# A change to a kernel

A Trainium2 kernel in Tile. Each change is traced through the code before it is run; then its result is given, and at the end why.

## The inputs

From the reference program:

~~~python
D_MODEL = 2048
BATCH = 1
SEQ = 256
DEPTH = 1
GRID_W = 64
CTX_LEN = 256
RET_HEADS = 8
RET_DK = 128
RET_DV = 128
RET_CHUNK = 128
RET_W = RET_HEADS * RET_DV
MLA_HEADS = 8
MLA_Q_LORA = 512
MLA_KV_LORA = 256
MLA_NOPE = 128
MLA_ROPE = 64
MLA_DV = 128
MLA_W = MLA_HEADS * MLA_DV
Q_BLOCK = 128
MIX_W = RET_W + MLA_W
IN_SIZES = (RET_HEADS * RET_DK, RET_HEADS * RET_DK, RET_W, RET_W, MLA_Q_LORA, MLA_KV_LORA, MLA_ROPE)
IN_W = sum(IN_SIZES)
N_GROUPS = 4
EXPERTS_PER_GROUP = 8
TOP_K = 2
D_EXPERT = 512
ROPE_BASE = 10000.0
EPS = 1e-6
DEEPNORM_ALPHA = (2.0 * DEPTH) ** 0.25
DEEPNORM_BETA = (8.0 * DEPTH) ** -0.25
F32 = jnp.float32
kernel_name = 'hybrid_retention_mla_hmoe_diffusion_block'
~~~

The reference program's inputs, by name, type and shape:

~~~text
x: float32 [1, 256, 2048]
c: float32 [1, 2048]
ctx: float32 [1, 256, 2048]
c_ctx: float32 [2048]
w_ada: float32 [1, 2048, 12288]
b_ada: float32 [1, 12288]
w_in: float32 [1, 2048, 4928]
ret_decay: float32 [1, 2, 8]
ret_gn_w: float32 [1, 1024]
mla_q_norm: float32 [1, 512]
mla_kv_norm: float32 [1, 256]
w_uq: float32 [1, 512, 1536]
w_ukv: float32 [1, 256, 2048]
w_o: float32 [1, 2048, 2048]
ln1_w: float32 [1, 2048]
ln1_b: float32 [1, 2048]
router_group_w: float32 [1, 2048, 4]
router_group_b: float32 [1, 4]
router_expert_w: float32 [1, 4, 2048, 8]
router_expert_b: float32 [1, 4, 8]
expert_w_gate: float32 [1, 4, 8, 2048, 512]
expert_w_up: float32 [1, 4, 8, 2048, 512]
expert_w_down: float32 [1, 4, 8, 512, 2048]
ln2_w: float32 [1, 2048]
ln2_b: float32 [1, 2048]
~~~

## The kernel

This version passes the check below. Parts that the changes do not touch are left out, as marked.

~~~python
import math
from contextlib import ExitStack
import numpy as np
import concourse.bass as bass
import concourse.tile as tile
from concourse import mybir
from concourse.bass import ds
from concourse._compat import with_exitstack
F32 = mybir.dt.float32
F32R = mybir.dt.float32r
I32 = mybir.dt.int32
U32 = mybir.dt.uint32
AF = mybir.ActivationFunctionType
OP = mybir.AluOpType
AX = mybir.AxisListType
PSUM = bass.MemoryType.PSUM
D = 2048
S = 256
KB = D // 128
H = 8
E = 32
CAP = 64
LOOKAHEAD = 14
EARLY = (7, 14)
LAT = 8
CUT = 1536
EPS = 1e-6
ALPHA = 2.0 ** 0.25
KSCALE = 128.0 ** -0.5
ASCALE = 192.0 ** -0.5
STAGES = [(0, 1), (1, 1), (2, 2), (4, 4), (8, 4), (12, 4)]
ADA_V = [[0] * 10, [0] * 10, [0] * 5, [1] * 10, [1] * 10, [2] * 4 + [1] * 6]
ADA_V_MLA = 2
ADA_G_WO = 1
ADA_PER = {1: 16, 2: 8, 3: 4, 4: 4}
NBW = [512] * 9 + [320]
NBC = [512 * i for i in range(10)]
CTX_NB = (2, 3, 4, 5, 9)
def win_chunks(si):
    nk = STAGES[si][1]
    if si == len(STAGES) - 1:
        order = [2, 3, 4, 5, 0, 1, 9, 8, 6, 7]
    else:
        order = [0, 1, 6, 7, 8, 2, 3, 4, 5, 9]
    per = max(1, 4 // nk)
    return [order[i:i + per] for i in range(0, 10, per)]
_C = {}
# ... lines 48 to 52 left out
CW = _C["cq"][0]
CR = _o
_C["rf"], _C["rb"], _C["xr"] = (_o, 384), (_o + 384, 384), (_o + 768, 512)
CT = _o + 1280
_W = {}
# ... lines 58 to 61 left out
SW = _o
def const_table():
    t = np.zeros((128, CT), np.float32)
    def put(name, a):
        o, w = _C[name]
        t[:, o:o + w] = np.asarray(a, np.float32).reshape(128, w)
# ... lines 68 to 81 left out
    rows, cols = np.repeat(np.arange(4), 64), np.tile(np.arange(64), 4)
    def rope(half):
        inv = np.float32(10000.0) ** (-np.arange(0, half, 2, dtype=np.float32) / np.float32(half))
        ang = np.stack([pos.astype(np.float32)[:, None] * inv[None] for pos in (rows, cols)], 1)
        ang = ang.reshape(2, 128, -1).transpose(1, 0, 2).astype(np.float64)
        return np.cos(ang), np.sin(ang)
# ... lines 88 to 99 left out
def tile_kernel(ctx: ExitStack, tc, a, out):
    nc = tc.nc
    V, A, T, G, SP = nc.vector, nc.scalar, nc.tensor, nc.gpsimd, nc.sync
    cst = ctx.enter_context(tc.tile_pool(name="cst", bufs=1))
    st = ctx.enter_context(tc.tile_pool(name="st", bufs=4))
    sa = ctx.enter_context(tc.tile_pool(name="sa", bufs=2))
    ps = ctx.enter_context(tc.tile_pool(name="ps", bufs=1, space=PSUM))
    def bank(tag, bufs):
        return ps.tile([128, 512], F32, name="p" + tag, tag=tag, bufs=bufs)
    def bankA():
        return bank("A", 5)
    def bankT():
        return bank("T", 2)
    def stream(src, width=2048, pool=None):
        t = (pool or st).tile([128, 2048], F32, name="st", tag="st")
        SP.dma_start(t[:, :width], src)
        return t
    def dram2(ap, offset, rows, width):
        return bass.AP(tensor=ap.tensor, offset=ap.offset + offset, ap=[[width, rows], [1, width]])
    def bcast(ap, offset, width):
        return bass.AP(tensor=ap.tensor, offset=ap.offset + offset, ap=[[0, 128], [1, width]])
    sm = cst.tile([128, SW], F32)
    SP.dma_start(sm, a["small"])
    ct = cst.tile([128, CW], F32)
    SP.dma_start(ct, a["consts"][:, :CW])
    rot = {}
    def C(name):
        o, w = _C[name]
        return ct[:, o:o + w] if o < CW else rot["t"][:, o - CW:o - CW + w]
    def W(name):
        o, w = _W[name]
        return sm[:, o:o + w]
    ident = C("ident")
    def transpose(dst, src):
        T.transpose(dst, src, ident)
    c2 = cst.tile([128, KB, 2], F32)
    A.activation(c2, W("cT").rearrange("p (k s) -> p k s", s=2), AF.Silu)
    ones = cst.tile([128, 128], F32)
    G.memset(ones, 1.0)
    eps = cst.tile([128, 1], F32)
    G.memset(eps, EPS)
    def affine(eng, hp, mean, rstd, wt, b, nbias):
        if eng is V:
            V.scalar_tensor_tensor(hp, hp, mean, wt, op0=OP.subtract, op1=OP.mult)
            V.scalar_tensor_tensor(hp, hp, rstd, b, op0=OP.mult, op1=OP.add)
        else:
            A.activation(hp, hp, AF.Identity, bias=nbias, scale=rstd)
            G.tensor_tensor(hp, hp, wt, op=OP.mult)
            G.tensor_tensor(hp, hp, b, op=OP.add)
    def rstd_of(dst, var):
        A.activation(dst, var, AF.Sqrt, bias=eps)
        V.reciprocal(dst, dst)
    def plain_norm(pool, src, dst, n=4, name="bn"):
        stats = pool.tile([128, n, 6], F32, name=name + "s", bufs=2)
        for j in range(n):
            V.bn_stats(stats[:, j], src[:, 512 * j:512 * j + 512])
        mv = pool.tile([128, 2], F32, name=name + "m", bufs=2)
        V.bn_aggr(mv, stats.rearrange("p n s -> p (n s)"))
        rs = pool.tile([128, 1], F32, name=name + "r", bufs=2)
        rstd_of(rs, mv[:, 1:2])
        V.tensor_scalar(dst, src, mv[:, 0:1], rs, op0=OP.subtract, op1=OP.mult)
    right = ExitStack()
    whl = right.enter_context(tc.tile_pool(name="whl", bufs=2, side="right"))
    accp = right.enter_context(tc.tile_pool(name="accp", bufs=1, side="right"))
    accs = {}
    modt = cst.tile([128, 2, KB], F32)
    ada_v = [(m, k) for m in (3, 4, 2) for k in range(KB)]
    ada_g = [(5, k) for k in range(KB)]
    def ada_finish(m):
        acc = accs[m]
        if m in (3, 4):
            p = bankT()
            for k in range(KB):
                T.matmul(p[:, k:k + 1], acc[:, 128 * k:128 * k + 128], ones[:, 0:1], start=True, stop=True)
            if m == 4:
                V.tensor_scalar(modt[:, 1], p[:, :KB], 1.0, None, op0=OP.add)
            else:
                V.tensor_copy(modt[:, 0], p[:, :KB])
        else:
            for j in range(4):
                p = bankT()
                T.matmul(p, ones, acc[:, 512 * j:512 * j + 512], start=True, stop=True)
                A.copy(acc[:, 512 * j:512 * j + 512], p)
    def ada_steps(nv, ng):
        for todo, n in ((ada_v, nv), (ada_g, ng)):
            for _ in range(min(n, len(todo))):
                ada_step(*todo.pop(0))
    def ada_step(m, k):
        if k == 0:
            accs[m] = (cst if m in (4, 5) else accp).tile([128, D], F32, name="ada_acc")
            G.memset(accs[m], 0.0)
            G.dma_start(accs[m][0:1, :], a["b25"][m - 2:m - 1, :])
        w = stream(dram2(a["ada25"], ((m - 2) * KB + k) * 128 * D, 128, D), pool=sa)
        for j in range(2):
            sl = slice(1024 * j, 1024 * j + 1024)
            V.scalar_tensor_tensor(accs[m][:, sl], w[:, sl], c2[:, k, 0:1], accs[m][:, sl],
                                   op0=OP.mult, op1=OP.add)
        if k == KB - 1 and m in (3, 4):
            ada_finish(m)
    pB = ExitStack()
    prjM = pB.enter_context(tc.tile_pool(name="prjM", bufs=1))
    pR = ExitStack()
    prjR = pR.enter_context(tc.tile_pool(name="prjR", bufs=1))
    rot["t"] = prjM.tile([128, CR - CW], F32, name="rot")
    cqall = prjM.tile([128, 1024], F32, name="cqall")
    kvall = prjM.tile([128, 1536], F32, name="kvall")
    pl = {n: prjR.tile([128, 2, 1024], F32, name="l" + n) for n in ("q", "k", "v", "g")}
    pc = {n: prjR.tile([128, 2, 1024], F32, name="c" + n) for n in ("k", "v")}
# ... lines 208 to 210 left out
    NB_TO = [("q", 0), ("q", 512), ("k", 0), ("k", 512), ("v", 0), ("v", 512), ("g", 0), ("g", 512),
             ("cq", 0), ("kv", 0)]
    def hi_lo(hi, lo, src, eng=None):
        A.copy(hi, src)
        (eng or V).tensor_tensor(lo, src, hi, op=OP.subtract)
    def split_w(w, nk, width):
        hi = whl.tile([128, 2, 512], F32R, name="whi")
        lo = whl.tile([128, 2, 512], F32R, name="wlo")
        hi_lo(hi[:, :nk, :width], lo[:, :nk, :width], w)
        return hi, lo
    def split4(w):
        hl = [whl.tile([128, 2, 512], F32R, name=n).rearrange("p a (b c) -> p (a b) c", b=2) for n in ("whi", "wlo")]
        hi_lo(*hl, w, G)
        return hl
    def matmul3(p, l, rr, first=True, last=True):
        T.matmul(p, l[0], rr[0], start=first, stop=False)
        T.matmul(p, l[0], rr[1], start=False, stop=False)
        T.matmul(p, l[1], rr[0], start=False, stop=last)
    rts = ExitStack()
    R = {}
    def rope(buf, t, cn, sn, heads, half, tmp, eng=None, name=None):
# ... lines 232 to 240 left out
        if name:
            tm = [tmp.tile([128, 512], F32, name=name, bufs=4) for i in range(2)]
        else:
            tm = [tmp.tile([128, 256], F32, name=f"rp{i}{'p' if e is G else ''}", bufs=1) for i in range(2)]
# ... lines 245 to 251 left out
    def ret_setup():
        rt = rts.enter_context(tc.tile_pool(name="rt", bufs=2))
        rfb = rt.tile([128, 1280], F32, name="rfb", bufs=1)
        SP.dma_start(rfb, a["consts"][:, CR:])
        dec = rt.tile([128, 16], F32, name="r_dec", bufs=1)
        SP.dma_start(dec, bcast(a["decay"], 0, 16))
        lg = rt.tile([128, 16], F32, name="r_lg", bufs=1)
        u = rt.tile([128, 16], F32, name="r_u", bufs=1)
        w2 = rt.tile([128, 16], F32, name="r_w2", bufs=1)
        z = rt.tile([128, 16], F32, name="r_z", bufs=1)
        V.tensor_scalar(z, dec, -1.0, None, op0=OP.mult)
        V.tensor_tensor(z, z, dec, op=OP.min)
        A.activation(u, z, AF.Exp)
        V.tensor_scalar(z, u, 2.0, None, op0=OP.add)
        V.reciprocal(z, z)
        V.tensor_tensor(u, u, z, op=OP.mult)
        V.tensor_tensor(w2, u, u, op=OP.mult)
# ... lines 269 to 272 left out
        V.tensor_tensor(z, z, u, op=OP.mult)
        V.tensor_scalar(lg, dec, 0.0, None, op0=OP.min)
        V.scalar_tensor_tensor(lg, z, -2.0, lg, op0=OP.mult, op1=OP.add)
        ze = rt.tile([128, 2, 16], F32, name="ze", bufs=1)
# ... lines 277 to 281 left out
        V.tensor_scalar(ze, ze, KSCALE, None, op0=OP.mult)
        R.update(rt=rt, rfb=rfb, lg=lg, ze=ze, Dt={}, xq={},
                 stat=rt.tile([128, 2, H, 6], F32, name="stat", bufs=1),
                 mv=rt.tile([128, 2, H, 2], F32, name="mv", bufs=1))
    def ret_tables(h):
        rt, lg, rfb = R["rt"], R["lg"], R["rfb"]
        Dt = rt.tile([128, 384], F32, name="Dt")
        Eb = rt.tile([128, 384], F32, name="Eb", bufs=1)
        A.activation(Dt, rfb[:, 0:384], AF.Exp, scale=lg[:, h:h + 1])
        A.activation(Eb, rfb[:, 384:768], AF.Exp, scale=lg[:, 8 + h:9 + h])
        G.tensor_tensor(Dt, Dt, Eb, op=OP.mult)
        G.tensor_tensor(Dt[:, 128:256], Dt[:, 128:256], ident, op=OP.add)
        xq = rt.tile([128, 2, 256], F32, name="xq")
        for d in range(2):
            A.activation(xq[:, d], rfb[:, 768 + 256 * d:1024 + 256 * d], AF.Exp, scale=lg[:, 8 * d + h:8 * d + h + 1])
        R["Dt"][h], R["xq"][h] = Dt, xq
    def ret_head(h):
# ... lines 299 to 301 left out
        hs = slice(128 * h, 128 * h + 128)
        pS = bankA()
        for t in range(2):
            vz = rt.tile([128, 256], F32, name="vz")
# ... lines 306 to 309 left out
        Ssb = rt.tile([128, 256], F32, name="Ssb")
# ... lines 311 to 314 left out
        qk = rt.tile([128, 512], F32, name="qk")
# ... lines 316 to 322 left out
        AM = rt.tile([128, 2, 256], F32, name="AM")
# ... lines 324 to 336 left out
    def ret_norm(h0):
        rt, mv = R["rt"], R["mv"]
        y = pl["q"]
        rs = rt.tile([128, 2, 4], F32, name="rs")
        rstd_of(rs, mv[:, :, h0:h0 + 4, 1])
        nm = rt.tile([128, 2, 4], F32, name="nm")
        V.scalar_tensor_tensor(nm, mv[:, :, h0:h0 + 4, 0], -1.0, rs, op0=OP.mult, op1=OP.mult)
        for t in range(2):
            for h in range(h0, h0 + 4):
                hs = slice(128 * h, 128 * h + 128)
                A.activation(y[:, t, hs], y[:, t, hs], AF.Identity, bias=nm[:, t, h - h0:h - h0 + 1],
                             scale=rs[:, t, h - h0:h - h0 + 1])
    def ret_out(h0):
        y = pl["q"]
        cs = slice(128 * h0, 128 * h0 + 512)
# ... lines 352 to 364 left out
    def mla_latents():
# ... lines 366 to 374 left out
        ss = R["rt"].tile([128, 2, 8], F32, name="ss", bufs=1)
        for i, (src, width, _, _, _) in enumerate(tasks):
            if i % 2 == 0 or i < 2:
                sqb = xhp.tile([128, 512], F32R, name="xhi" if i % 4 else "xlo").bitcast(F32)
# ... lines 379 to 383 left out
        for i, (src, width, _, _, _) in enumerate(tasks):
            V.tensor_scalar(sqs[i], src, ss[:, 1, i:i + 1], None, op0=OP.mult)
        kp2 = xhp.tile([128, 512], F32, name="row", bufs=1).rearrange("p (t n) -> p t n", t=4)
# ... lines 387 to 389 left out
        for i, (_, width, c0, dstT, wn) in enumerate(tasks):
# ... lines 391 to 402 left out
    xhp = xhs.enter_context(tc.tile_pool(name="xh", bufs=6, side="right"))
    xns = ExitStack()
    xnp = xns.enter_context(tc.tile_pool(name="xn", bufs=1))
    csil = xnp.tile([128, KB, 32], F32)
    G.memset(csil, 0.0)
    V.tensor_copy(csil[:, :, 0:2], c2)
    bsel = xnp.tile([128, KB, 4], F32)
# ... lines 410 to 413 left out
    xn = xnp.tile([128, 4, D], F32)
    def rows_in(name):
        for t in range(2):
            tt = t + 2 * (name == "ctx")
            SP.dma_start(xn[:, tt], a[name][128 * t:128 * t + 128, :])
            plain_norm(xnp, xn[:, tt], xn[:, tt])
    rows_in("x")
    modc = xnp.tile([128, KB, 4], F32)
    def gemv_plan(si):
        k0, nk = STAGES[si]
        w = nk * 128
        per = ADA_PER[nk]
# ... lines 426 to 429 left out
        def piece(j, m):
            def go():
                if "p" not in box:
                    box["p"] = bank("G", 1)
                p = box["p"]
                c = stream(dram2(a["ada01"], base + (m * nch + j) * 128 * per * w, 128, per * w), per * w)
                for kk in range(per):
                    k = j * per + kk
                    g = 2 * m + (k % 2)
                    T.matmul(p[32 * g:32 * g + 32, :w], csil[:, k], c[:, kk * w:kk * w + w],
                             start=(k < 2), stop=(k >= KB - 2))
            return go
        def last():
            row = xhp.tile([128, 512], F32, name="row", bufs=1)
            A.copy(row[:, :w], box["p"][:, :w])
            q = bank("G", 1)
            for j in range(nk):
                T.matmul(q[:, 4 * j:4 * j + 4], row[:, 128 * j:128 * j + 128], C("sel"),
                         start=True, stop=True)
            V.tensor_tensor(modc[:, k0:k0 + nk].rearrange("p k s -> p (k s)"), q[:, :4 * nk],
                            bsel[:, k0:k0 + nk].rearrange("p k s -> p (k s)"), op=OP.add)
# ... lines 451 to 454 left out
    XH = {}
    def xhat(k, s):
        if k not in XH:
            XH[k] = (xhp.tile([128, 512], F32R, name="xhi"), xhp.tile([128, 512], F32R, name="xlo"))
        hi, lo = XH[k]
        p = bankT()
        for t in range(2):
            transpose(p[:, 128 * t:128 * t + 128], xn[:, 2 * s + t, 128 * k:128 * k + 128])
        full = xhp.tile([128, 256], F32, name="xf", bufs=2)
        sl = slice(256 * s, 256 * s + 256)
        A.activation(full, p[:, :256], AF.Identity, bias=modc[:, k, s:s + 1], scale=modc[:, k, 2 + s:3 + s])
        A.copy(hi[:, sl], full)
        V.tensor_tensor(lo[:, sl], full, hi[:, sl], op=OP.subtract)
# ... lines 468 to 542 left out
    mixp = right.enter_context(tc.tile_pool(name="mixp", bufs=1, side="right"))
    mix = []
    def mix_half():
        hl = [mixp.tile([128, H, S], F32R, name=f"mix{len(mix)}{j}") for j in range(2)]
        mix.append(hl)
        return hl
# ... lines 549 to 555 left out
    mixp = right.enter_context(tc.tile_pool(name="mixa", bufs=1, side="right"))
    ahi, alo = mix_half()
    with tc.tile_pool(name="ml", bufs=1) as ml, tc.tile_pool(name="ml2", bufs=2) as ml2:
        cqT, kvT, kpT = mla["cqT"], mla["kvT"], mla["kpT"]
        wq = stream(dram2(a["wuq"], 2 * 128 * D, 128, D)).rearrange("p (k n) -> p k n", k=4)
        qr = ml2.tile([128, 4, S], F32, name="PT").rearrange("p (t a) n -> p t (a n)", t=2)
# ... lines 562 to 567 left out
        cq = [ml.tile([128, 4, S], F32R, name=f"cq{j}") for j in range(2)]
        kv = [ml.tile([128, 2, 512], F32R, name=f"kv{j}") for j in range(2)]
        kr = [ml.tile([128, 512], F32R, name=f"kr{j}") for j in range(3)]
# ... lines 571 to 574 left out
        for rows, none, t in ((up_, dn, kr[1]), (dn, up_, kr[2])):
            V.tensor_tensor(t[rows], kpT[rows], kr[0][rows], op=OP.subtract)
            V.tensor_tensor(t[none], kr[0][none], kr[0][none], op=OP.subtract)
        qa = ml.tile([128, H, S], F32R)
# ... lines 579 to 588 left out
        UP = {}
        def up(g):
# ... lines 591 to 596 left out
            kn = [ml2.tile([128, 2, 512], F32R, name=f"kn{j}") for j in range(2)]
            vn = ml2.tile([128, 4, 256], F32, name="vn")
            qn = [ml2.tile([128, 2, S], F32R, name=f"qn{j}") for j in range(2)]
# ... lines 600 to 618 left out
        PP = {}
        def scores(hd, t):
# ... lines 621 to 627 left out
            sc = ml2.tile([128, 4], F32, name="sc", bufs=4)
            V.tensor_reduce(sc[:, 0:1], p, axis=AX.X, op=OP.max)
            V.tensor_scalar(sc[:, 1:2], sc[:, 0:1], -ASCALE, None, op0=OP.mult)
            P = ml2.tile([128, 512], F32, name="P", bufs=4)
# ... lines 632 to 635 left out
        def flip(hd):
            PT = ml2.tile([128, 4, S], F32, name="PT")
            for t in range(2):
                P = PP.pop((hd, t))
                pt = bankT()
                for j in range(4):
                    transpose(pt[:, 128 * j:128 * j + 128], P[:, 128 * j:128 * j + 128])
                A.copy(PT[:, :, 128 * t:128 * t + 128], pt.rearrange("p (j q) -> p j q", j=4))
            return PT
        def attend(hd, PT):
            vn = UP[hd // 2][1]
            h = hd % 2
            p = bankA()
            for j in range(4):
                T.matmul(p[:, :S], vn[:, j, 128 * h:128 * h + 128], PT[:, j], start=(j == 0), stop=(j == 3))
            hi_lo(ahi[:, hd], alo[:, hd], p[:, :S])
        up(0)
        for hd in range(H):
            scores(hd, 0)
            if hd:
                PT = flip(hd - 1)
# ... lines 657 to 662 left out
        attend(H - 1, flip(H - 1))
    pB.close()
    ada_steps(48, 0)
    ring = ctx.enter_context(tc.tile_pool(name="ring", bufs=9))
    late = ctx.enter_context(tc.tile_pool(name="late", bufs=1))
    h = late.tile([128, 2, D], F32)
    for t in range(2):
        SP.dma_start(h[:, t], a["x"][128 * t:128 * t + 128, :])
    mod2 = accs[2]
    hs = late.tile([128, 2, 6], F32)
    rk = late.tile([128, 2, E], F32)
    gt = late.tile([128, 2, E], F32)
    flag = late.tile([128, 1], I32)
    wrm = late.tile([128, KB, 40], F32)
    SP.dma_start(wrm.rearrange("p k n -> p (k n)"), a["wr"])
    rc = late.tile([128, 4, 40], F32)
    rcp = bank("G", 1)
    def wide(v):
        return v[:, :, None].to_broadcast([128, KB, 40])
    def router_consts():
        x = sa.tile([128, 2048], F32, name="st", tag="st")
        pr = [x[:, 640 * i:640 * i + 640].rearrange("p (k n) -> p k n", k=KB) for i in range(3)]
        bias = x[:, 1920:1960]
# ... lines 686 to 694 left out
        return bias
    def router_consts_sum(bias):
        p = bankT()
        T.matmul(p[:, 0:160], ones, rc.rearrange("p i n -> p (i n)"), start=True, stop=True)
        V.tensor_tensor(rc[:, 0], p[:, 0:40], bias, op=OP.add)
        V.memset(rc[:, 0, 4:8], -3.0e38)
        V.tensor_copy(rc[:, 1:4].rearrange("p i n -> p (i n)"), p[:, 40:160])
    def router_part(n, half):
        slot = max(n - half, 0)
        tq = mod2[:, 512 * slot:512 * slot + 512].rearrange("p (k n) -> p k n", k=2)
        p = bankT()
        for j in range(2):
            k = 4 * n + 2 * half + j
            for t in range(2):
                transpose(p[:, 256 * j + 128 * t:256 * j + 128 * t + 128], h[:, t, 128 * k:128 * k + 128])
        (A.copy if half else V.tensor_copy)(tq, p.rearrange("p (k n) -> p k n", k=2))
        for j in range(2):
            k = 4 * n + 2 * half + j
            T.matmul(rcp[:40, :S], wrm[:, k], tq[:, j], start=(k == 0), stop=(k == KB - 1))
    L = late.tile([128, 2, 40], F32)
    with tc.tile_pool(name="wo", bufs=1) as wo:
        st1 = wo.tile([128, 2, 4, 6], F32)
# ... lines 717 to 749 left out
        for half in range(2):
            router_part(3, half)
        for t in range(2):
# ... lines 753 to 755 left out
            V.tensor_tensor(hs[:, t, 3:4], hs[:, t, 2:3], hs[:, t, 1:2], op=OP.mult)
        def first_norm(t, c0, c1, eng):
            affine(eng, h[:, t, c0:c1], hs[:, t, 0:1], hs[:, t, 1:2], lnw[:, c0:c1], lnb[:, c0:c1], hs[:, t, 3:4])
        for t in range(2):
            first_norm(t, CUT, D, G)
        first_norm(0, 0, CUT, V)
        lT = st.tile([128, 2048], F32, name="st", tag="st")
# ... lines 763 to 766 left out
        for t in range(2):
            V.scalar_tensor_tensor(L[:, t], rc[:, 3], hs[:, t, 2:3], pL[:, 64 * t:64 * t + 40], op0=OP.mult, op1=OP.add)
            V.scalar_tensor_tensor(L[:, t], L[:, t], hs[:, t, 1:2], rc[:, 2], op0=OP.mult, op1=OP.add)
            V.tensor_scalar(hs[:, t, 2:3], L[:, t, 4:5], -1.0 / D, None, op0=OP.mult)
            V.scalar_tensor_tensor(L[:, t], rc[:, 1], hs[:, t, 2:3], L[:, t], op0=OP.mult, op1=OP.add)
        first_norm(1, 0, CUT, V)
    right.close()
    mod5 = accs[5]
    nnp = ctx.enter_context(tc.tile_pool(name="nnp", bufs=1, side="right"))
    nn = nnp.tile([128, 2, D], F32)
    ro = ctx.enter_context(tc.tile_pool(name="ro", bufs=1))
    for t in range(2):
        for j, (c0, c1) in enumerate(((CUT, D), (0, CUT))):
            A.activation(nn[:, t, c0:c1], h[:, t, c0:c1], AF.Square, bias=hs[:, t, 2:3],
                         accum_out=hs[:, t, 4 + j:5 + j])
        V.tensor_tensor(hs[:, t, 4:5], hs[:, t, 4:5], hs[:, t, 5:6], op=OP.add)
        A.activation(hs[:, t, 4:5], hs[:, t, 4:5], AF.Sqrt, bias=eps, scale=1.0 / D)
        V.reciprocal(hs[:, t, 4:5], hs[:, t, 4:5])
        V.tensor_tensor(hs[:, t, 5:6], hs[:, t, 2:3], hs[:, t, 4:5], op=OP.mult)
        V.scalar_tensor_tensor(L[:, t], L[:, t], hs[:, t, 4:5], rc[:, 0], op0=OP.mult, op1=OP.add)
        if t:
            A.activation(nn[:, t], h[:, t], AF.Identity, bias=hs[:, t, 5:6], scale=hs[:, t, 4:5])
        else:
            G.tensor_scalar(nn[:, t], h[:, t], hs[:, t, 4:5], hs[:, t, 5:6], op0=OP.mult, op1=OP.add)
    def tl(shape, name, dt=F32):
        return ro.tile([128, 2] + shape, dt, name=name)
    iota = C("iota")
    gm, gi, gf = tl([8], "gm"), tl([8], "gi", U32), tl([8], "gf")
    em, ei, ef = tl([8], "em"), tl([8], "ei", U32), tl([8], "ef")
# ... lines 796 to 816 left out
    def router_weights():
        w = tl([4], "w")
        ge = tl([4], "gex")
        for t in range(2):
            V.tensor_scalar(w[:, t, 2:3], gm[:, t, 0:1], -1.0, None, op0=OP.mult)
            A.activation(ge[:, t], L[:, t, 0:4], AF.Exp, bias=w[:, t, 2:3], accum_out=w[:, t, 3:4])
        V.tensor_tensor(w[:, :, 1:2], em[:, :, 1:2], em[:, :, 0:1], op=OP.subtract)
        A.activation(w[:, :, 1:2], w[:, :, 1:2], AF.Exp)
        V.tensor_scalar(w[:, :, 0:1], w[:, :, 1:2], 1.0, None, op0=OP.add)
        V.tensor_tensor(w[:, :, 0:1], w[:, :, 0:1], w[:, :, 3:4], op=OP.mult)
        V.reciprocal(w[:, :, 0:1], w[:, :, 0:1])
        V.tensor_tensor(w[:, :, 1:2], w[:, :, 1:2], w[:, :, 0:1], op=OP.mult)
        for t in range(2):
            V.tensor_scalar(gt[:, t], iota[:, 0:E], ef[:, t, 1:2], w[:, t, 1:2], op0=OP.is_equal, op1=OP.mult)
            V.scalar_tensor_tensor(gt[:, t], o1[:, t], w[:, t, 0:1], gt[:, t], op0=OP.mult, op1=OP.add)
        for t in range(2):
            A.activation(h[:, t], h[:, t], AF.Copy, scale=ALPHA)
        p = bankA()
        for t in range(2):
            T.matmul(p[:, 0:32], ones, sel[:, t], start=(t == 0), stop=(t == 1))
        cm = ro.tile([128, 1], F32)
        V.tensor_reduce(cm, p[:, 0:32], axis=AX.X, op=OP.max)
        V.tensor_copy(flag, cm)
    mo = ctx.enter_context(tc.tile_pool(name="mo", bufs=2))
    last = (E - 2) * 12
    order = [i for i in range(last + 8) if i not in EARLY] + list(range(last + 12, last + 20))
    for n in range(4):
        order += [last + 8 + n, last + 20 + n]
    fetched, early = {}, {}
    def expert_chunk(i):
        if i in early:
            return early.pop(i)
        pos = order.index(i)
        while len(fetched) <= min(pos + LOOKAHEAD, len(order) - 1):
            j = len(fetched)
            pool = (st, sa, ring)[(j % 15 >= 4) + (j % 15 >= 6)]
            fetched[order[j]] = stream(dram2(a["wexp"], order[j] * 128 * D, 128, D), pool=pool)
        return fetched[i]
    def early_chunks():
        for i, name in zip(EARLY, ("Dm", "xg")):
            t = mo.tile([128, D], F32, name=name, **({"bufs": 1} if name == "Dm" else {}))
            SP.dma_start(t, dram2(a["wexp"], i * 128 * D, 128, D))
            early[i] = t
    def gather_some(xg, k4, oh, width):
        p = bankT()
        for j in range(4):
            for t in range(2):
                T.matmul(p[:, 128 * j:128 * j + width], nn[:, t, 128 * (k4 + j):128 * (k4 + j) + 128],
                         oh[:, t, :width], start=(t == 0), stop=(t == 1))
        for j in range(4):
            k = k4 + j
            src = p[:, 128 * j:128 * j + width]
            if j % 2:
                A.activation(xg[:, k, :width], src, AF.Identity, bias=modt[:, 0, k:k + 1],
                             scale=modt[:, 1, k:k + 1])
            else:
                V.tensor_scalar(xg[:, k, :width], src, modt[:, 1, k:k + 1], modt[:, 0, k:k + 1],
                                op0=OP.mult, op1=OP.add)
    def new_xg():
        return mo.tile([128, D], F32, name="xg").rearrange("p (k n) -> p k n", k=KB)
    def gate_up(xg, c0, src, before=None):
        pg = bankA()
        for kc in range(8):
            if before is not None:
                before(kc)
            c = src(kc).rearrange("p (k n) -> p k n", k=2)
            for kk in range(2):
                k = 2 * kc + kk
                for cg in range(2):
                    T.matmul(pg[64 * cg:64 * cg + 64], xg[:, k, c0:c0 + 64], c[:, kk, 512 * cg:512 * cg + 512],
                             start=(k == 0), stop=(k == KB - 1))
        hid = mo.tile([128, 256], F32, name="hid")
        A.activation(hid, pg[:, :256], AF.Silu)
        V.tensor_tensor(hid, pg[:, 256:512], hid, op=OP.mult)
        pt = bankT()
        for j in range(2):
            transpose(pt[:, 128 * j:128 * j + 128], hid[:, 128 * j:128 * j + 128])
        hT = mo.tile([128, 2, 128], F32, name="hT")
        A.copy(hT.rearrange("p j s -> p (j s)"), pt[:, :256])
        return hT
    def down(hT, src, Dm, half, n):
        rows = slice(64 * half, 64 * half + 64)
        c = src(8 + n).rearrange("p (f n) -> p f n", f=4)
        pd = bankA()
        for f in range(4):
            for cg in range(2):
                T.matmul(pd[64 * cg:64 * cg + 64, :256], hT[:, f % 2, 64 * (f // 2):64 * (f // 2) + 64],
                         c[:, f, 256 * cg:256 * cg + 256], start=(f == 0), stop=(f == 3))
        for cg in range(2):
            sl = slice(512 * n + 256 * cg, 512 * n + 256 * cg + 256)
            V.tensor_tensor(Dm[rows, sl], pd[64 * cg:64 * cg + 64, :256], mod5[rows, sl], op=OP.mult)
    def scatter(Dm, sT, K, n):
        sl = slice(512 * n, 512 * n + 512)
        for t in range(2):
            p = bankA()
            T.matmul(p, sT[:K, t, :], Dm[:K, sl], start=True, stop=True)
            V.tensor_tensor(h[:, t, sl], p, h[:, t, sl], op=OP.add)
    def overflow():
        v = nc.values_load(flag[0:1, 0:1], min_val=0, max_val=256)
        with tc.If(v > CAP):
            with tc.For_i(0, E, 1) as e:
                with tc.For_i(1, S // CAP, 1) as c:
                    rc = mo.tile([128, 2, 1], F32, name="rc", bufs=1)
                    gc = mo.tile([128, 2, 1], F32, name="gc", bufs=1)
                    V.tensor_copy(rc, rk[:, :, ds(e, 1)])
                    V.tensor_copy(gc, gt[:, :, ds(e, 1)])
                    io = mo.tile([128, 64], F32, name="io", bufs=1)
                    V.tensor_copy(io, C("iota")[:, ds(c * CAP + 1, CAP)])
                    oh = mo.tile([128, 2, 64], F32, name="ohf", bufs=1)
                    go = mo.tile([128, 2, 64], F32, name="gof", bufs=1)
                    for t in range(2):
                        V.tensor_scalar(oh[:, t], io, rc[:, t], None, op0=OP.is_equal)
                        V.tensor_scalar(go[:, t], io, rc[:, t], gc[:, t], op0=OP.is_equal, op1=OP.mult)
                    p = bankT()
                    for t in range(2):
                        transpose(p[:64, 128 * t:128 * t + 128], go[:, t])
                    sT = mo.tile([128, 2, 128], F32, name="sT")
                    V.tensor_copy(sT[:64].rearrange("p t n -> p (t n)"), p[:64, :256])
                    xg = new_xg()
                    for k4 in range(0, KB, 4):
                        gather_some(xg, k4, oh, 64)
                    w = new_xg().rearrange("p k n -> p (k n)")
                    def src(j):
                        SP.dma_start(w, a["wexp"][ds(e, 1), j].rearrange("o p c -> (o p) c"))
                        return w
                    Dm = mo.tile([128, D], F32, name="Dm", bufs=1)
                    hT = gate_up(xg, 0, src)
                    for n in range(4):
                        down(hT, src, Dm, 0, n)
                        scatter(Dm, sT, 64, n)
    def norm2_weights(kc):
        v, n = kc // 4, kc % 4
        p = bankT()
        for j in range(4):
            k = KB * v + 4 * n + j
            T.matmul(p[:, 128 * j:128 * j + 128], W("ln2")[:, k:k + 1].to_broadcast([128, 128]), ident,
                     start=True, stop=True)
        A.copy(nn[:, v, 512 * n:512 * n + 512], p)
    st2 = mo.tile([128, 2, 4, 6], F32, name="st2", bufs=1)
    expert_chunk(0)
    early_chunks()
    for pr in range(E // 2):
        oh = mo.tile([128, 2, 128], F32, name="oh")
        for t in range(2):
            for s in range(2):
                V.tensor_scalar(oh[:, t, 64 * s:64 * s + 64], C("iota")[:, 1:65],
                                rk[:, t, 2 * pr + s:2 * pr + s + 1], None, op0=OP.is_equal)
        xg = new_xg()
        src = [lambda j, e=2 * pr + s: expert_chunk(e * 12 + j) for s in range(2)]
        final = pr == E // 2 - 1
        if pr:
            for k4 in range(0, KB, 4):
                gather_some(xg, k4, oh, 128)
            hT = [gate_up(xg, 0, src[0], norm2_weights if final else None)]
        else:
            hT = [gate_up(xg, 0, src[0], lambda kc: kc % 2 or gather_some(xg, 2 * kc, oh, 128))]
            router_weights()
            ada_finish(5)
        go = mo.tile([128, 2, 128], F32, name="go")
        for t in range(2):
            for s in range(2):
                e = 2 * pr + s
                V.tensor_scalar(go[:, t, 64 * s:64 * s + 64], C("iota")[:, 1:65], rk[:, t, e:e + 1], gt[:, t, e:e + 1],
                                op0=OP.is_equal, op1=OP.mult)
        p = bankT()
        for t in range(2):
            transpose(p[:, 128 * t:128 * t + 128], go[:, t])
        sT = mo.tile([128, 2, 128], F32, name="sT")
        V.tensor_copy(sT.rearrange("p t n -> p (t n)"), p[:, :256])
        Dm = mo.tile([128, D], F32, name="Dm", bufs=1)
        if not final:
            for n in range(4):
                down(hT[0], src[0], Dm, 0, n)
        hT.append(gate_up(xg, 64, src[1]))
        for n in range(5):
            if n < 4 and final:
                down(hT[0], src[0], Dm, 0, n)
            if n:
                scatter(Dm, sT, 128, n - 1)
                if final:
                    for t in range(2):
                        V.bn_stats(st2[:, t, n - 1], h[:, t, 512 * n - 512:512 * n])
            if n < 4:
                down(hT[1], src[1], Dm, 1, n)
        if pr == 4:
            overflow()
    lnw, lnb = nn[:, 0], nn[:, 1]
    mv2 = mo.tile([128, 2, 4], F32, name="mv2", bufs=1)
    for t in range(2):
        V.bn_aggr(mv2[:, t, 0:2], st2[:, t].rearrange("p n s -> p (n s)"))
        rstd_of(mv2[:, t, 2:3], mv2[:, t, 1:2])
        if t:
            V.scalar_tensor_tensor(mv2[:, t, 3:4], mv2[:, t, 0:1], -1.0, mv2[:, t, 2:3], op0=OP.mult, op1=OP.mult)
    for t, c0, c1, eng in ((0, 0, 512, V), (1, 0, 448, G), (0, 512, 1024, V), (0, 1024, 1536, V), (1, 448, 896, G),
                           (0, 1536, 2048, V), (1, 896, 1472, V), (1, 1472, 2048, V)):
# ... lines 1012 to 1036 left out
        per = ADA_PER[nk]
# ... lines 1038 to 1064 left out
def kernel(**inputs):
    import concourse.bacc as _bacc
    from concourse.bass_utils import run_bass_kernel_spmd as _run
    nc = _bacc.Bacc("TRN2", target_bir_lowering=False, num_devices=1)
    arrays = {f"in_{k}_dram": v for k, v in layout(inputs).items()}
    a = {k[3:-5]: nc.dram_tensor(k, v.shape, mybir.dt.from_np(v.dtype), kind="ExternalInput").ap()
         for k, v in arrays.items()}
    out = nc.dram_tensor("out_0_dram", (S, D), F32, kind="ExternalOutput").ap()
    with tile.TileContext(nc) as tc:
        tile_kernel(tc, a, out)
    r = _run(nc, [arrays], core_ids=[0])
    return r.results[0]["out_0_dram"].reshape(1, S, D)
~~~

## The check

Each version is built for the chip and then run in the instruction-level simulator with its race detector on. The run must end, and the outputs must be finite and agree with the reference within bounds. A version can fail by a data race, a semaphore race, a deadlock, NaN or inf, wrong values, a read of memory that it has not written, or a refusal by the build. The simulator fills memory that was never written with NaN and refuses most reads of bytes that still belong to an earlier tile. Tile gives a tile its slot at its first write; tiles of one tag take their slots in the order in which the code first writes them, while other ready work may be reordered; a deadlock over slots is found when the kernel is built.

## Change 1, to the kernel above

~~~diff
--- before.py
+++ after.py
@@ -20,8 +20,8 @@
 H = 8
 E = 32
 CAP = 64
-LOOKAHEAD = 14
-EARLY = (7, 14)
+RING = 7
+LOOKAHEAD = 5 + RING
 LAT = 8
 CUT = 1536
 EPS = 1e-6
@@ -663,7 +663,7 @@
         attend(H - 1, flip(H - 1))
     pB.close()
     ada_steps(48, 0)
-    ring = ctx.enter_context(tc.tile_pool(name="ring", bufs=9))
+    ring = ctx.enter_context(tc.tile_pool(name="ring", bufs=RING))
     late = ctx.enter_context(tc.tile_pool(name="late", bufs=1))
     h = late.tile([128, 2, D], F32)
     for t in range(2):
@@ -772,22 +772,27 @@
         first_norm(1, 0, CUT, V)
     right.close()
     mod5 = accs[5]
-    nnp = ctx.enter_context(tc.tile_pool(name="nnp", bufs=1, side="right"))
-    nn = nnp.tile([128, 2, D], F32)
+    nns = ExitStack()
+    nnp = nns.enter_context(tc.tile_pool(name="nnp", bufs=1, side="right"))
+    nnh = [nnp.tile([128, 2, D], F32R, name=f"nn{j}") for j in range(2)]
     ro = ctx.enter_context(tc.tile_pool(name="ro", bufs=1))
+    nnfs = ExitStack()
+    nnfp = nnfs.enter_context(tc.tile_pool(name="nnfp", bufs=2, side="right"))
+    nnf = [nnfp.tile([128, D], F32, name="nnf") for t in range(2)]
     for t in range(2):
         for j, (c0, c1) in enumerate(((CUT, D), (0, CUT))):
-            A.activation(nn[:, t, c0:c1], h[:, t, c0:c1], AF.Square, bias=hs[:, t, 2:3],
+            A.activation(nnf[t][:, c0:c1], h[:, t, c0:c1], AF.Square, bias=hs[:, t, 2:3],
                          accum_out=hs[:, t, 4 + j:5 + j])
         V.tensor_tensor(hs[:, t, 4:5], hs[:, t, 4:5], hs[:, t, 5:6], op=OP.add)
         A.activation(hs[:, t, 4:5], hs[:, t, 4:5], AF.Sqrt, bias=eps, scale=1.0 / D)
         V.reciprocal(hs[:, t, 4:5], hs[:, t, 4:5])
         V.tensor_tensor(hs[:, t, 5:6], hs[:, t, 2:3], hs[:, t, 4:5], op=OP.mult)
         V.scalar_tensor_tensor(L[:, t], L[:, t], hs[:, t, 4:5], rc[:, 0], op0=OP.mult, op1=OP.add)
-        if t:
-            A.activation(nn[:, t], h[:, t], AF.Identity, bias=hs[:, t, 5:6], scale=hs[:, t, 4:5])
-        else:
-            G.tensor_scalar(nn[:, t], h[:, t], hs[:, t, 4:5], hs[:, t, 5:6], op0=OP.mult, op1=OP.add)
+        for c0 in (0, D // 2):
+            cs = slice(c0, c0 + D // 2)
+            V.tensor_scalar(nnf[t][:, cs], h[:, t, cs], hs[:, t, 4:5], hs[:, t, 5:6], op0=OP.mult, op1=OP.add)
+            hi_lo(nnh[0][:, t, cs], nnh[1][:, t, cs], nnf[t][:, cs])
+    nnfs.close()
     def tl(shape, name, dt=F32):
         return ro.tile([128, 2] + shape, dt, name=name)
     iota = C("iota")
@@ -839,41 +844,36 @@
         V.tensor_copy(flag, cm)
     mo = ctx.enter_context(tc.tile_pool(name="mo", bufs=2))
     last = (E - 2) * 12
-    order = [i for i in range(last + 8) if i not in EARLY] + list(range(last + 12, last + 20))
+    order = list(range(last + 8)) + list(range(last + 12, last + 20))
     for n in range(4):
         order += [last + 8 + n, last + 20 + n]
-    fetched, early = {}, {}
+    fetched = {}
     def expert_chunk(i):
-        if i in early:
-            return early.pop(i)
         pos = order.index(i)
         while len(fetched) <= min(pos + LOOKAHEAD, len(order) - 1):
             j = len(fetched)
-            pool = (st, sa, ring)[(j % 15 >= 4) + (j % 15 >= 6)]
+            pool = (st, sa, ring)[(j % (6 + RING) >= 4) + (j % (6 + RING) >= 6)]
             fetched[order[j]] = stream(dram2(a["wexp"], order[j] * 128 * D, 128, D), pool=pool)
         return fetched[i]
-    def early_chunks():
-        for i, name in zip(EARLY, ("Dm", "xg")):
-            t = mo.tile([128, D], F32, name=name, **({"bufs": 1} if name == "Dm" else {}))
-            SP.dma_start(t, dram2(a["wexp"], i * 128 * D, 128, D))
-            early[i] = t
-    def gather_some(xg, k4, oh, width):
+    def new_xg():
+        return mo.tile([128, KB, 256], F32, name="xg", bufs=1)
+    def gather_two(xg, k2, oh, width):
         p = bankT()
-        for j in range(4):
-            for t in range(2):
-                T.matmul(p[:, 128 * j:128 * j + width], nn[:, t, 128 * (k4 + j):128 * (k4 + j) + 128],
-                         oh[:, t, :width], start=(t == 0), stop=(t == 1))
-        for j in range(4):
-            k = k4 + j
-            src = p[:, 128 * j:128 * j + width]
-            if j % 2:
+        for j in range(2):
+            k = k2 + j
+            ks = slice(128 * k, 128 * k + 128)
+            for i in range(4):
+                T.matmul(p[:, 256 * j:256 * j + width], nnh[i % 2][:, i // 2, ks], oh[:, i // 2, :width],
+                         start=(i == 0), stop=(i == 3))
+        for j in range(2):
+            k = k2 + j
+            src = p[:, 256 * j:256 * j + width]
+            if j:
                 A.activation(xg[:, k, :width], src, AF.Identity, bias=modt[:, 0, k:k + 1],
                              scale=modt[:, 1, k:k + 1])
             else:
                 V.tensor_scalar(xg[:, k, :width], src, modt[:, 1, k:k + 1], modt[:, 0, k:k + 1],
                                 op0=OP.mult, op1=OP.add)
-    def new_xg():
-        return mo.tile([128, D], F32, name="xg").rearrange("p (k n) -> p k n", k=KB)
     def gate_up(xg, c0, src, before=None):
         pg = bankA()
         for kc in range(8):
@@ -888,13 +888,30 @@
         hid = mo.tile([128, 256], F32, name="hid")
         A.activation(hid, pg[:, :256], AF.Silu)
         V.tensor_tensor(hid, pg[:, 256:512], hid, op=OP.mult)
+        return hid
+    def flip_hid(hid):
         pt = bankT()
         for j in range(2):
             transpose(pt[:, 128 * j:128 * j + 128], hid[:, 128 * j:128 * j + 128])
         hT = mo.tile([128, 2, 128], F32, name="hT")
         A.copy(hT.rearrange("p j s -> p (j s)"), pt[:, :256])
         return hT
-    def down(hT, src, Dm, half, n):
+    def places(oh, rank, c0, width, first):
+        for t in range(2):
+            V.tensor_scalar(oh[:, t, c0:c0 + width], first, rank[:, t], None, op0=OP.is_equal)
+    def back(oh, gates, width):
+        p = bankT()
+        for t in range(2):
+            transpose(p[:width, 128 * t:128 * t + 128], oh[:, t].bitcast(F32))
+        sT = mo.tile([128, 2, 128], F32R, name="sT")
+        V.tensor_copy(sT[:width].rearrange("p t n -> p (t n)"), p[:width, :256])
+        q = bankT()
+        for t in range(2):
+            T.matmul(q[:width, 0:2], oh[:, t].bitcast(F32), gates[:, t], start=(t == 0), stop=(t == 1))
+        gcol = mo.tile([128, 2], F32, name="gcol")
+        V.tensor_copy(gcol[:width], q[:width, 0:2])
+        return sT, gcol
+    def down(hT, src, Dm, gcol, half, n):
         rows = slice(64 * half, 64 * half + 64)
         c = src(8 + n).rearrange("p (f n) -> p f n", f=4)
         pd = bankA()
@@ -904,45 +921,45 @@
                          c[:, f, 256 * cg:256 * cg + 256], start=(f == 0), stop=(f == 3))
         for cg in range(2):
             sl = slice(512 * n + 256 * cg, 512 * n + 256 * cg + 256)
-            V.tensor_tensor(Dm[rows, sl], pd[64 * cg:64 * cg + 64, :256], mod5[rows, sl], op=OP.mult)
+            V.scalar_tensor_tensor(Dm[rows, sl], pd[64 * cg:64 * cg + 64, :256], gcol[rows, half:half + 1],
+                                   mod5[rows, sl], op0=OP.mult, op1=OP.mult)
     def scatter(Dm, sT, K, n):
         sl = slice(512 * n, 512 * n + 512)
+        hl = [mo.tile([128, 512], F32R, name=f"D{j}") for j in range(2)]
+        hi_lo(hl[0][:K], hl[1][:K], Dm[:K, sl])
         for t in range(2):
             p = bankA()
-            T.matmul(p, sT[:K, t, :], Dm[:K, sl], start=True, stop=True)
+            for j in range(2):
+                T.matmul(p, sT[:K, t, :], hl[j][:K], start=(j == 0), stop=(j == 1))
             V.tensor_tensor(h[:, t, sl], p, h[:, t, sl], op=OP.add)
+    def new_Dm():
+        return mo.tile([128, D], F32, name="Dm", bufs=1)
     def overflow():
         v = nc.values_load(flag[0:1, 0:1], min_val=0, max_val=256)
         with tc.If(v > CAP):
             with tc.For_i(0, E, 1) as e:
                 with tc.For_i(1, S // CAP, 1) as c:
                     rc = mo.tile([128, 2, 1], F32, name="rc", bufs=1)
-                    gc = mo.tile([128, 2, 1], F32, name="gc", bufs=1)
+                    gc = mo.tile([128, 2, 2], F32, name="gc", bufs=1)
                     V.tensor_copy(rc, rk[:, :, ds(e, 1)])
-                    V.tensor_copy(gc, gt[:, :, ds(e, 1)])
+                    for j in range(2):
+                        V.tensor_copy(gc[:, :, j:j + 1], gt[:, :, ds(e, 1)])
                     io = mo.tile([128, 64], F32, name="io", bufs=1)
                     V.tensor_copy(io, C("iota")[:, ds(c * CAP + 1, CAP)])
-                    oh = mo.tile([128, 2, 64], F32, name="ohf", bufs=1)
-                    go = mo.tile([128, 2, 64], F32, name="gof", bufs=1)
-                    for t in range(2):
-                        V.tensor_scalar(oh[:, t], io, rc[:, t], None, op0=OP.is_equal)
-                        V.tensor_scalar(go[:, t], io, rc[:, t], gc[:, t], op0=OP.is_equal, op1=OP.mult)
-                    p = bankT()
-                    for t in range(2):
-                        transpose(p[:64, 128 * t:128 * t + 128], go[:, t])
-                    sT = mo.tile([128, 2, 128], F32, name="sT")
-                    V.tensor_copy(sT[:64].rearrange("p t n -> p (t n)"), p[:64, :256])
-                    xg = new_xg()
-                    for k4 in range(0, KB, 4):
-                        gather_some(xg, k4, oh, 64)
-                    w = new_xg().rearrange("p k n -> p (k n)")
+                    oh = mo.tile([128, 2, 64], F32R, name="ohf", bufs=1)
+                    places(oh, rc, 0, 64, io)
+                    sT, gcol = back(oh, gc, 64)
+                    xf = new_xg().rearrange("p k n -> p (k n)")
+                    xg, Dm = xf[:, 0:1024].rearrange("p (k n) -> p k n", k=KB), xf[:, D:2 * D]
+                    for k2 in range(0, KB, 2):
+                        gather_two(xg, k2, oh, 64)
+                    w = new_Dm()
                     def src(j):
                         SP.dma_start(w, a["wexp"][ds(e, 1), j].rearrange("o p c -> (o p) c"))
                         return w
-                    Dm = mo.tile([128, D], F32, name="Dm", bufs=1)
-                    hT = gate_up(xg, 0, src)
+                    hT = flip_hid(gate_up(xg, 0, src))
                     for n in range(4):
-                        down(hT, src, Dm, 0, n)
+                        down(hT, src, Dm, gcol, 0, n)
                         scatter(Dm, sT, 64, n)
     def norm2_weights(kc):
         v, n = kc // 4, kc % 4
@@ -951,56 +968,63 @@
             k = KB * v + 4 * n + j
             T.matmul(p[:, 128 * j:128 * j + 128], W("ln2")[:, k:k + 1].to_broadcast([128, 128]), ident,
                      start=True, stop=True)
-        A.copy(nn[:, v, 512 * n:512 * n + 512], p)
+        A.copy(lnwb[:, v, 512 * n:512 * n + 512], p)
     st2 = mo.tile([128, 2, 4, 6], F32, name="st2", bufs=1)
     expert_chunk(0)
-    early_chunks()
-    for pr in range(E // 2):
-        oh = mo.tile([128, 2, 128], F32, name="oh")
-        for t in range(2):
-            for s in range(2):
-                V.tensor_scalar(oh[:, t, 64 * s:64 * s + 64], C("iota")[:, 1:65],
-                                rk[:, t, 2 * pr + s:2 * pr + s + 1], None, op0=OP.is_equal)
+    def new_places(q):
+        oh = mo.tile([128, 2, 256], F32R, name="oh")
+        for s in range(4):
+            places(oh, rk[:, :, 4 * q + s:4 * q + s + 1], 64 * s, 64, C("iota")[:, 1:65])
+        return oh
+    def gather_all(q, between=None):
+        ohs[q] = new_places(q)
         xg = new_xg()
-        src = [lambda j, e=2 * pr + s: expert_chunk(e * 12 + j) for s in range(2)]
-        final = pr == E // 2 - 1
-        if pr:
-            for k4 in range(0, KB, 4):
-                gather_some(xg, k4, oh, 128)
-            hT = [gate_up(xg, 0, src[0], norm2_weights if final else None)]
-        else:
-            hT = [gate_up(xg, 0, src[0], lambda kc: kc % 2 or gather_some(xg, 2 * kc, oh, 128))]
-            router_weights()
-            ada_finish(5)
-        go = mo.tile([128, 2, 128], F32, name="go")
-        for t in range(2):
-            for s in range(2):
-                e = 2 * pr + s
-                V.tensor_scalar(go[:, t, 64 * s:64 * s + 64], C("iota")[:, 1:65], rk[:, t, e:e + 1], gt[:, t, e:e + 1],
-                                op0=OP.is_equal, op1=OP.mult)
-        p = bankT()
-        for t in range(2):
-            transpose(p[:, 128 * t:128 * t + 128], go[:, t])
-        sT = mo.tile([128, 2, 128], F32, name="sT")
-        V.tensor_copy(sT.rearrange("p t n -> p (t n)"), p[:, :256])
-        Dm = mo.tile([128, D], F32, name="Dm", bufs=1)
-        if not final:
-            for n in range(4):
-                down(hT[0], src[0], Dm, 0, n)
-        hT.append(gate_up(xg, 64, src[1]))
-        for n in range(5):
-            if n < 4 and final:
-                down(hT[0], src[0], Dm, 0, n)
-            if n:
-                scatter(Dm, sT, 128, n - 1)
-                if final:
-                    for t in range(2):
-                        V.bn_stats(st2[:, t, n - 1], h[:, t, 512 * n - 512:512 * n])
-            if n < 4:
-                down(hT[1], src[1], Dm, 1, n)
-        if pr == 4:
-            overflow()
-    lnw, lnb = nn[:, 0], nn[:, 1]
+        for k2 in range(0, KB, 2):
+            gather_two(xg, k2, ohs[q], 256)
+            if between and k2 == 4:
+                between()
+        return xg
+    ohs = {0: new_places(0)}
+    xg = new_xg()
+    for q in range(E // 4):
+        for pq in range(2):
+            pr = 2 * q + pq
+            final = pr == E // 2 - 1
+            src = [lambda j, e=2 * pr + s: expert_chunk(e * 12 + j) for s in range(2)]
+            if final:
+                nns.close()
+                lnwb = ctx.enter_context(tc.tile_pool(name="lnp", bufs=1, side="right")).tile([128, 2, D], F32, name="lnwb")
+            if pr:
+                hid = gate_up(xg, 128 * pq, src[0], norm2_weights if final else None)
+            else:
+                hid = gate_up(xg, 0, src[0], lambda kc: gather_two(xg, 2 * kc, ohs[0], 256))
+                router_weights()
+                ada_finish(5)
+            sT, gcol = back(ohs[q][:, :, 128 * pq:128 * pq + 128], gt[:, :, 2 * pr:2 * pr + 2], 128)
+            hT = [flip_hid(hid)]
+            Dm = new_Dm()
+            if not final:
+                for n in range(4):
+                    down(hT[0], src[0], Dm, gcol, 0, n)
+            hid = gate_up(xg, 128 * pq + 64, src[1])
+            if pq and not final and q != 2:
+                xg = gather_all(q + 1, lambda: hT.append(flip_hid(hid)))
+            else:
+                hT.append(flip_hid(hid))
+            for n in range(5):
+                if n < 4 and final:
+                    down(hT[0], src[0], Dm, gcol, 0, n)
+                if n:
+                    scatter(Dm, sT, 128, n - 1)
+                    if final:
+                        for t in range(2):
+                            V.bn_stats(st2[:, t, n - 1], h[:, t, 512 * n - 512:512 * n])
+                if n < 4:
+                    down(hT[1], src[1], Dm, gcol, 1, n)
+            if pr == 5:
+                overflow()
+                xg = gather_all(q + 1)
+    lnw, lnb = lnwb[:, 0], lnwb[:, 1]
     mv2 = mo.tile([128, 2, 4], F32, name="mv2", bufs=1)
     for t in range(2):
         V.bn_aggr(mv2[:, t, 0:2], st2[:, t].rearrange("p n s -> p (n s)"))
~~~

### Trace

1. The diff, hunk by hunk.
 - Constants: `EARLY` goes, `RING = 7`, `LOOKAHEAD = 12`.
 - Pool `ring`: 9 slots of 8 KiB become 7.
 - Normalised rows: `nn` (F32, 16 KiB) becomes `nnh`, two F32R tiles of 16 KiB. A temporary `nnf` pool (2 x 8 KiB, right side) is closed after use.
 - Chunk fetch: modulus 13, no early chunks.
 - `new_xg`: [128,16,256], one slot. `gather_two` uses a T bank per two k.
 - `gate_up` returns `hid`; `flip_hid`, `places` and `back` are new, with tags `sT` (F32R) and `gcol`.
 - `down` multiplies by `gcol`; `scatter` splits `Dm` into tags `D0`, `D1`.
 - `overflow`: uses the `xg` slot for xg and Dm, the `Dm` slot for weights, and moves to pr 5.
 - Expert loop: groups of four experts. `nns` closes and pool `lnp` opens at pr 15.

2. Does the chunk rotation reuse a live slot? A call at position pos fetches through j = pos+12, and j%13 gives st 0-3, sa 4-5, ring 6-12, so 4+2+7 slots. At pos 0, j = 0..12 fill all 13. At pos 1, j = 13 takes the st slot of j = 0, whose matmuls are already written. At the end the code asks for 360-367, 372-379, then 368, 380, 369, 381 and so on, as `order` does. Each request is one position past the last, and slot j-13 always belongs to the preceding chunk. That closes it.

3. Are the gather operands and indices right? `nnh[i % 2][:, i // 2, ks]` runs hi t0, lo t0, hi t1, lo t1, with start at i=0 and stop at i=3. The two groups take columns 0:256 and 256:512 of one bank. The second group's start clears written-bits after the first has finished, which by the Trainium skill's PSUM page clears bits and not data. Experts are 4q+s at column 64s. For pr 5 (q=2, pq=1), columns 128:256 are experts 10 and 11, and `gt[:, :, 10:12]` matches. At pr 0, `gather_two(xg, 2*kc, ...)` writes k = 2kc and 2kc+1 just before `gate_up` reads them. Indices agree.

4. Is the gate applied to the right rows? `q[:width, 0:2]` is oh.T @ gates, so row p holds the gate of its token under both experts. `down` takes `gcol[rows, half:half+1]`: rows 0:64 column 0, rows 64:128 column 1. In overflow `gc` has both columns equal and half is 0. `gt` is written by `router_weights()` before the first `back`. `gcol` and `mod5` both start at 64*half, so the two SBUF inputs share a quadrant, and `pd` is the only PSUM input. Legal and right.

5. Are F32R operands written as F32R? `nnh` and `D0`/`D1` come from `hi_lo`, `oh` from `tensor_scalar`, `sT` from `tensor_copy`. Values 0 and 1 are exact, and hi plus lo keeps the precision. `back` bitcasts both `oh` uses to F32, beside F32 `ident` and F32 `gates`. Types are consistent.

6. Can the single `xg` slot deadlock? At pr 1 `gather_all(1)` comes after `gate_up(xg, 192, ...)`. The new xg writes wait for those matmuls, which come before the gather matmuls in the code. The flip at k2 = 4 needs `hid`, an `hT` slot, which the previous pair's `down` matmuls free, and a T bank, freed by the evacuations before it. At pr 5 `q != 2` is false, so the old xg is dead when `overflow()` takes the slot, and `gather_all(3)` follows. In overflow, xg is floats 0:1024 and Dm 2048:4096, disjoint. No cycle appears.

7. Is `lnwb` written over live `nnh`? The last gather is `gather_all(7)` at pr 13, and `nns.close()` comes at pr 15, with `nnfs` already closed above it on the right side. `lnwb` is assigned before `norm2_weights` runs. `norm2_weights` fills v = 0,1 and n = 0..3, all eight blocks. That closes too.

8. Does it all fit? The change removes 16 KiB of ring and adds 16 KiB of `nnh`. It also adds `D0` and `D1`: 2 names x 2 slots x 2048 = 8192 bytes. `oh` grows by 2048, `go` saves 2048, `gof` saves 512. `xg` is 16384 either way. Net growth is about 7.5 KiB, so a byte sum is due. By the Trainium skill's SBUF page a partition has 224 KiB less 16 KiB scratch, about 208 KiB (212992 bytes).

9. Lower bound at pr 0 to 13, bytes per partition.
 - cst: one `ada_acc` slot 8192; `ones` 512; `c2` 128; `modt` 128; `eps` 4; `ct` at least ident 128 + iota 257 + sel 4 columns = 1556; `sm` at least cT 32 + ln2 32 columns = 256. Sum 10776.
 - st and sa: 6 x 8192 = 49152. ring: 57344.
 - late: h 16384, hs 48, rk 256, gt 256, flag 4, wrm 2560, rc 640, L 320. Sum 20468.
 - nnh: 32768. Running total 170508.
 - mo: xg 16384, Dm 8192, D0/D1 8192, oh 4096, sT 2048, hid 2048, hT 2048, ohf 512, io 256, st2 192, mv2 32, rc/gc/gcol 40. Sum 44040. Total 214548.
 - ro: six [2,8] tiles 384, w and gex 64, cm 4. Total 215000.
 This exceeds 212992 by 2008 bytes before padding or the left-out tiles (`o1` and `sel` would add about 512).

10. Does the same sum admit the passing version? The first part is the same 170508 (ring 73728, nn 16384). mo was xg 16384, Dm 8192, oh 2048, go 2048, sT 2048, hid and hT 4096, ohf and gof 1024, io 256, st2/mv2 224, small 16: 36336. With ro 452 the total is 207296, which leaves 5696 bytes. The growth of about 7700 is larger. Another point tests the limit: while `wo` is open, cst 10776 + late 20468 + st/sa/ring 122880 + whl 16384 + accp 8192 + mix 32768 = 211468. That also stays just under 212992, so the limit is consistent with the passing code.

11. Can any counted tile be absent together with the rest? `nnp` stays open until pr 15, while all the mo tags belong to one pool opened before pr 0. `nnf` (16 KiB) is closed and not counted. The reserved sizes stand together.

12. Weighing. Rotation, gates, slots and orders close in steps 2 to 7. The space sum is over by about 2 KiB as a lower bound, and the build would meet it before any run. The doubt is the exact capacity the allocator grants, since the Trainium skill gives it as approximate. The forecast is a refusal for lack of SBUF.

Verdict before the run: the build refuses it (chance of passing: 30 in 100).

### Result

The version was refused by the build.

~~~text
ValueError: Not enough space for pool "mo" with 43.09375 kb per partition, max_allocated=0 in MemoryType.SB. There was 39.40625 kb per partition left
  Pool allocated at kernel.py:845
  line 1098, in kernel: tile_kernel(tc, a, out)
~~~

## Trying a fix

Step 9 found this fault: its mo sum, 44040 bytes, is the message's 43.09375 kb before padding. Against 39.40625 kb left, 3.6875 kb is missing. `RING = 7` sets it off; one slot fewer frees 8 KiB, and fetch distance and modulus follow that constant.

~~~diff
--- before.py
+++ after.py
@@ -21,5 +21,5 @@
 E = 32
 CAP = 64
-RING = 7
+RING = 6
 LOOKAHEAD = 5 + RING
 LAT = 8
~~~

The pool `mo` then finds 47.40625 kb for its 43.09375, with 4.3125 kb spare. `LOOKAHEAD` becomes 11 and the modulus 12, matching 4 + 2 + 6 slots, so each fetch still takes the slot of the preceding position. The pool `lnp` opens only after 32 KiB of `nnh` is released. What remains is a fault the refusal hid, in the F32R paths or the single `xg` slot; steps 3 to 7 make that less likely. Chance of passing: 84 in 100.

The patched version passed the check.

The run confirms that one `ring` slot less lets the build fit and that the version passes; it was not run on a chip. The patch cures the fault. It gives up one chunk of prefetch. "`RING = 7` sets it off" is false: the ring shrank from 9 slots, and the growth that this does not pay for is in `mo`. One buffer each for `D0` and `D1` would free 4096 bytes there, enough by the count, but untried.

## Why change 1 failed

The slots of all open pools must fit in a partition together: the rule comes from the message, the sizes from the code.

The two `ring` slots given up (16384 bytes) are spent by the second `nnh` tile (16384). The space before `mo` is therefore the same as in the passing kernel, whose `mo` needs 36384 bytes with small tiles rounded to 32, and has 3968 to spare.

The growth of `mo` is 7744: mainly the 8192 of `hl = [mo.tile([128, 512], F32R, name=f"D{j}") for j in range(2)]` and 64 for `gcol`. The larger `oh` is offset by the dropped `go`, and `gof` saves 512.

On a chip. The build refuses this version, so no program exists and nothing reaches a chip.

The trace in hindsight. Steps 8 to 11 decided it, with the pool sum in step 9 as the core. Its `mo` total is 88 bytes low, which is the rounding of `rc`, `gc` and `gcol`. Its overrun of 2008 was stated as a lower bound; the real one is 3776. Step 10 is false where it says of the passing version "which leaves 5696 bytes": the message and the same base give 3968. Its conclusion stands, since the growth exceeds both. The `ct` and `sm` widths rested on left-out lines and were taken as minimums. The result settles the doubt over capacity. The closures in steps 2 to 7 are not tested by the refused build; the patched version keeps those lines, with a ring one slot shorter, and passes.

To carry over. When a change adds or enlarges tiles, even where it gives up slots of another pool, add up bytes per partition for all pools open together, counting each new name times its `bufs` and rounding small tiles up, and compare the net growth with the old kernel's spare space.
